# A change to a kernel

A Trainium2 kernel in raw Bass. Each change is traced through the code before it is run; then its result is given, and at the end why.

## The inputs

From the reference program:

~~~python
D_MODEL = 1024
BATCH = 1
SEQ = 512
DEPTH = 1
DEC_BATCH = 1
DEC_SEQ = 32
PAST_LEN = 256
CHUNK = 64
N_META = 16
ROPE_THETA = 500000.0
EPS = 1e-6
QBLOCK = 128
A_HEADS = 8
A_NOPE = 64
A_ROPE = 32
A_V = 64
A_QRANK = 256
A_KVRANK = 128
A_SCALE = (A_NOPE + A_ROPE) ** -0.5
B_HEADS = 8
B_HEAD_DIM = 64
B_ROT = B_HEAD_DIM // 4
B_SCALE = B_HEAD_DIM ** -0.5
IDX_HEADS = 8
IDX_DIM = 64
IDX_ROT = IDX_DIM // 4
IDX_TOPK = 256
IDX_W_SCALE = (IDX_HEADS * IDX_DIM) ** -0.5
PEER_HEADS = 8
PEER_DKEY = 128
N_KEYS = 128
N_EXPERTS = N_KEYS * N_KEYS
PEER_TOPK = 16
PEER_BLOCK = 256
IN_SPLITS = (A_QRANK, A_KVRANK, A_ROPE, B_HEADS * B_HEAD_DIM, B_HEAD_DIM, B_HEAD_DIM,
             IDX_HEADS * IDX_DIM, IDX_HEADS, IDX_DIM, D_MODEL, D_MODEL)
IN_COLS = A_QRANK + A_KVRANK + A_ROPE + B_HEADS * B_HEAD_DIM + 2 * B_HEAD_DIM + IDX_HEADS * IDX_DIM + IDX_HEADS + IDX_DIM + 2 * D_MODEL
kernel_name = 'hybrid_mla_dsa_peer_stream_step'
~~~

The reference program's inputs, by name, type and shape:

~~~text
x_prompt: float32 [1, 512, 1024]
x_sample: float32 [1, 32, 1024]
cache_a_latent: float32 [1, 1, 256, 128]
cache_a_kpe: float32 [1, 1, 256, 32]
cache_b_k: float32 [1, 1, 256, 64]
cache_b_v: float32 [1, 1, 256, 64]
cache_b_idx_k: float32 [1, 1, 256, 64]
meta_tokens: float32 [16, 1024]
ln1_g: float32 [1, 1024]
w_in: float32 [1, 1024, 3688]
a_q_norm_g: float32 [1, 256]
a_kv_norm_g: float32 [1, 128]
a_w_uq: float32 [1, 256, 768]
a_w_ukv: float32 [1, 128, 1024]
a_qk_g: float32 [1, 2, 96]
b_qk_g: float32 [1, 2, 64]
w_o_a: float32 [1, 512, 1024]
w_o_b: float32 [1, 512, 1024]
w_out: float32 [1, 1024, 1024]
ln2_g: float32 [1, 1024]
peer_wq: float32 [1, 1024, 1024]
peer_subkeys: float32 [1, 8, 2, 128, 64]
peer_u: float32 [1, 16384, 1024]
peer_v: float32 [1, 16384, 1024]
~~~

## The kernel

This version passes the check below. Parts that the changes do not touch are left out, as marked.

~~~python
import numpy as np
import concourse.bass as bass
from concourse import mybir
F32 = mybir.dt.float32
F32R = mybir.dt.float32r
BF16 = mybir.dt.bfloat16
U32 = mybir.dt.uint32
ALU = mybir.AluOpType
ACT = mybir.ActivationFunctionType
AX_X = mybir.AxisListType.X
P = 128
D = 1024
DC = D // P
SEQ, DEC, META, PAST = 512, 32, 16, 256
# ... lines 15 to 24 left out
H = 8
NOPE, ROPE, AV = 64, 32, 64
AQK = NOPE + ROPE
QRANK, KVRANK = 256, 128
HD = 64
# ... lines 30 to 41 left out
COLS = C_IW + H
PJ = COLS // 4
assert PJ * 4 == COLS and PJ <= 512
NKEY = 128
PH = 8
TOPE = 16
# ... lines 48 to 93 left out
def project(nc, io, m, sem):
    pl = Plan(nc, m.free)
# ... lines 96 to 106 left out
    pl = Plan(nc, m.ring + 2 * 4 * H * DEC)
# ... lines 108 to 119 left out
    ident = m.ident
# ... lines 121 to 128 left out
    with psum("ps_x", [P, DC, P]) as ps_x, psum("ps_pj", [P, 2, 512]) as ps_pj, \
# ... lines 130 to 135 left out
        s_step = sem("a_step")
# ... lines 137 to 155 left out
        s_qk = sem("a_qk")
# ... lines 157 to 169 left out
        before = {6: 5, 4: 6, 0: 4}
# ... lines 171 to 173 left out
        def _(sp):
            sp.dma_start(x2[0][0:DEC, :], io.x_sample[:, :]).then_inc(s_x[0], 16)
            sp.dma_start(x2[0][DEC:DEC + META, :], io.meta_tokens[:, :]).then_inc(s_x[0], 16)
            sp.dma_start(latc[:, :], io.lat_t[:, :]).then_inc(s_early, 16)
            sp.dma_start(w_ukv[:, :], io.w_ukv[:, :]).then_inc(s_early, 16)
            sp.dma_start(ln1[:, :], io.ln1[:, :]).then_inc(s_early, 16)
            sp.dma_start(gains[:, :], io.gains[:, :]).then_inc(s_early, 16)
            sp.dma_start(kpec[:, :, :], io.cache_kpe[:, :].rearrange("(a p) r -> p a r", p=P)).then_inc(s_early, 16)
            for c in range(4):
                sp.dma_start(w_tok[:, c, :, :], io.w_tok[c, :, :, :]).then_inc(s_win[c], 16)
            sp.dma_start(tabs[:, :, :], io.tabs[:, :, :]).then_inc(s_small, 16)
            sp.dma_start(qg[:, :], io.q_gain[:, :]).then_inc(s_small, 16)
            sp.dma_start(w_uq[:, :, :], io.w_uq[:, :, :]).then_inc(s_small, 16)
            sp.dma_start(x2[1][:, :], io.x_prompt[0:P, :]).then_inc(s_x[1], 16)
            for n, t in enumerate(FIRST):
                sp.wait_ge(s_norm, n + 1)
                buf = pr[n]
                for dst, c0, w in OUT_COLS:
# ... lines 192 to 194 left out
                    else:
                        sp.dma_start(io.new_s[dst][:, :], buf[0:DEC, c0:c0 + w]).then_inc(s_out[n], 16)
                        sp.dma_start(io.new_p[dst][0:META, :],
                                     buf[DEC:DEC + META, c0:c0 + w]).then_inc(s_out[n], 16)
            sp.wait_ge(s_out[0], 16 * 5 * 2)
            sp.wait_ge(s_out[1], 16 * 5)
        @block.gpsimd
        def _(pool):
            nc.gpsimd.memset(ident[:, :], 0.0).then_inc(s_ident, 1)
# ... lines 204 to 207 left out
        def _(act):
            act.dma_start(m.bik_at(KCACHE, PAST)[0:HD], io.bk_t[:, :]).then_inc(s_cache, 16)
            act.dma_start(m.bik_at(KCACHE, PAST)[HD:P], io.ik_t[:, :]).then_inc(s_cache, 16)
            for a in range(2):
                act.dma_start(m.vb_of(5 + a), io.cache_bv[P * a:P * (a + 1), :]).then_inc(s_cache, 16)
# ... lines 213 to 221 left out
            def tr_out(key):
                t, kind, g = key
# ... lines 224 to 250 left out
            def mm_out(t, kind):
                r = rows_of(t) if t < NT else P
                for j in range(2):
                    act.wait_ge(s_mm, mm_index[(t, kind, j)] + 1)
# ... lines 255 to 260 left out
                    else:
# ... lines 262 to 265 left out
                        nc.scalar.copy(m.va_of(t)[0:r, 4 * j:4 * j + 4, :], kv[:, :, NOPE:]).then_inc(s_mmc, 1)
# ... lines 267 to 303 left out
        def _(dve):
# ... lines 305 to 310 left out
            def x_scale(t):
                r, n = rows_of(t), nth[t]
                dve.wait_ge(s_x[n], 16 if t < 4 else 32)
                if n:
                    dve.wait_ge(s_xT, DC * n)
                step(v.tensor_tensor_reduce(out=xs[0:r, :], in0=x2[n][0:r, :], in1=x2[n][0:r, :],
                                            scale=1.0, scalar=0.0, op0=ALU.mult, op1=ALU.add,
                                            accum_out=stx[0:r, 0:1]), s_step)
                v.tensor_scalar(stx[:, 1:2], stx[:, 0:1], 1.0 / D, EPS, ALU.mult, ALU.add).then_inc(s_ms_x, 1)
                dve.wait_ge(s_rt_x, n + 1)
                step(v.reciprocal(stx[:, 3:4], stx[:, 2:3]), s_step)
                step(v.tensor_scalar(xs[0:r, :], x2[n][0:r, :], stx[0:r, 3:4], None, ALU.mult), s_xs)
# ... lines 323 to 387 left out
            def qk_norm(t):
# ... lines 389 to 419 left out
                if new:
                    tab = tabs[0:r, t, :]
                    rotate(q[:, :, NOPE:], tab[:, 0:ROPE], tab[:, ROPE:2 * ROPE], H, ROPE // 2).then_inc(s_qk, 1)
# ... lines 423 to 437 left out
        def _(pe):
            def x_transposes(t):
# ... lines 440 to 443 left out
                for c in range(DC):
                    nc.tensor.transpose(ps_x[:, c, 0:r], xs[0:r, P * c:P * (c + 1)],
                                        ident[0:r, 0:r]).then_inc(s_xT, 1)
# ... lines 447 to 458 left out
            def turn(key):
                t, kind, g = key
# ... lines 461 to 471 left out
                else:
                    pe.wait_ge(s_qk, turn_of[t] + 1)
# ... lines 474 to 519 left out
GROUP = 32
# ... lines 521 to 528 left out
KEEP = 32
# ... lines 530 to 532 left out
WRING = 4
UNITS = 3 * H
U = 2
PASSES = [(0, 1), (2,), (3,), (4,)]
NP = len(PASSES)
CHUNKS = 3 * DC + DC + 1 + PH + 2
# ... lines 539 to 546 left out
def first_block(i):
    return BLOCKS.index((i, 0))
# ... lines 549 to 564 left out
def ticks_at(b):
    p = b // SLOTS + 1
    if p >= NP:
# ... lines 568 to 571 left out
def places(nc, m):
    pl = Plan(nc, m.mid)
    m.buf_q = pl("bufq", [P, H, P])
    m.buf_b = pl("bufb", [P, H, P])
    m.free = pl.at
# ... lines 577 to 583 stand in the diff
    m.rel = pl("rel", [P, 2, KPROMPT])
    m.logit = pl("logit", [P, 2, KPROMPT])
    m.prob = pl("prob", [P, 2, KPROMPT])
    m.prob_t = pl("probT", [P, 2, 4, P])
    m.early = pl("early", [P, H, META])
    m.early_t = pl("earlyT", [P, P])
    m.best = pl("best", [P, 8])
    m.mx = pl("mx", [P, 2, 2])
    m.total = pl("total", [P, 2, H])
# ... lines 593 to 600 stand in the diff
    m.inv_n = pl("invn", [P, NSUMS])
    m.wch = [pl(f"wch{i}", [P, D]) for i in range(WRING)]
    m.sc = pl("sc", [P, GROUPS, PH2, 2, NKEY])
# ... lines 604 to 636 left out
    m.wide_mt = first("widemt", [P, DC, P + DEC])
    m.wide_sg = first("widesg", [P, 2, DC, P + DEC])
    assert first.at <= m.late
    first = Plan(nc, m.late)
    m.qh0 = first("qh0", [P, PH, DEC])
    m.sc0 = first("sc0", [P, 1, PH2, 2, NKEY])
    m.wide_h = first("wideh", [P, DC, P + DEC + META])
    m.key0 = first("key0", [P, 2, D])
    assert first.at <= m.cached, (first.at, m.cached)
def stream(nc, io, m, sem):
    vm, bias_a, bias_b, buf_q, buf_b, buf_h = m.vm, m.bias_a, m.bias_b, m.buf_q, m.buf_b, m.buf_h
    oab, qh, score = m.oab, m.qh, m.score
    rel, logit, prob = ([x[:, a, :] for a in range(2)] for x in (m.rel, m.logit, m.prob))
    prob_t = [m.prob_t[:, a, :, :] for a in range(2)]
    ln1, qg, px, pst, inv_n = m.ln1, m.qg, m.px, m.pst, m.inv_n
# ... lines 652 to 657 stand in the diff
    sq = m.rel[:, :, :].rearrange("p a k -> p (a k)")
    spin = m.logit[:, :, :].rearrange("p a k -> p (a k)")
    cq = m.prob[:, 0, 0:2 * P].rearrange("p (a k) -> p a k", a=2)
# ... lines 661 to 663 left out
    early, early_t, best, mx, total, inv, sg, part = m.early, m.early_t, m.best, m.mx, m.total, m.inv, m.sg, m.part
    xb, hrows, st, wch, sc, work, cand, top, val = m.xb, m.hrows, m.st, m.wch, m.sc, m.work, m.cand, m.top, m.val
# ... lines 666 to 669 left out
    qh0, sc0, wide_h, key0 = m.qh0, m.sc0, m.wide_h, m.key0
    hot = cand[:, :, :].rearrange("p h (i j) -> p (h i) j", i=TOPE)
    ident = m.ident
# ... lines 673 to 698 left out
    def keys(i):
        return META + P * (tile(i) + 1) if tile(i) < 4 else PAST + DEC
    def chunks(i):
        if tile(i) < 4:
            return [(META + P * j, P, j) for j in range(tile(i) + 1)]
        return [(0, P, 5), (P, P, 6), (PAST, DEC, 4)]
    def value(kind, h, r, j):
        return m.va_of(j)[0:r, h, :] if kind == "mla" else m.vb_of(j)[0:r, :]
# ... lines 707 to 711 left out
    def scored(i, u):
        q, nk = queries(i), keys(i)
# ... lines 714 to 719 stand in the diff
        q, nk = queries(i), keys(i)
        x = buf[0:q, 0:nk]
# ... lines 722 to 724 left out
    def heads_at(i):
        if i:
            return ps_f[:, 0:2, :].rearrange("p x (c k) -> p x c k", c=4)
        return ps_f[:, 2, 0:2 * 4 * DEC].rearrange("p (x c k) -> p x c k", x=2, c=4)
    def rows_at(i, c):
        return ps_f[:, c // 4, P * (c % 4):P * (c % 4) + P] if i else ps_f[:, 2, DEC * c:DEC * (c + 1)]
# ... lines 731 to 738 left out
    G_AT, Z_AT, O_AT, LN_AT, Q_AT = 0, 2 * DC, 3 * DC, 4 * DC, 4 * DC + 1
    ASKED = [PH2 * a + b for b in range(PH2) for a in range(GROUPS)]
# ... lines 741 to 748 stand in the diff
    def loads_of(p, j):
        return place[(p, j)] // WRING + 1
    def uses_of(p, j):
        n = place[(p, j)]
        return sum((j < K_AT and j != LN_AT) or j >= J_AT for _, j in loads[n % WRING:n + 1:WRING])
    def gate_at(p, k):
        n = 6 * len(PASSES[p])
        j, r = divmod(k, n)
        return (j, 0 if r == n // 3 else 1) if 0 <= j < DC and r in (n // 3, 2 * n // 3) else None
    def tanh_at(p, k):
        n = 6 * len(PASSES[p])
        j, r = divmod(k, n)
        return j if 0 <= j < DC and r == 2 * n // 3 + 1 else None
    psum = lambda name, shape: nc.psum_tensor(name, shape, F32)
    with psum("ps_h", [P, D]) as ps_h, psum("ps_v", [P, QD]) as ps_v, \
            psum("ps_f", [P, 5, 512]) as ps_f, nc.Block() as block:
# ... lines 765 to 770 stand in the diff
        s_xsn = sem("s_xsn")
        s_xt = sem("s_xt")
        s_ht = sem("s_ht")
# ... lines 774 to 785 left out
        s_pairc = sem("s_pairc")
        s_qk = sem("s_qk")
        s_qkt = sem("s_qkt")
        s_qkc = sem("s_qkc")
        s_new = sem("s_new")
        s_vm = sem("s_vm")
        s_x = [sem(f"s_x{a}") for a in range(2)]
        s_wl = [sem(f"s_wl{i}") for i in range(WRING)]
        s_wu = [sem(f"s_wu{i}") for i in range(WRING)]
        s_step = sem("s_step")
# ... lines 796 to 809 left out
        s_ot = sem("s_ot")
        s_otc = sem("s_otc")
        s_sig = sem("s_sig")
# ... lines 813 to 822 left out
        s_sc = sem("s_sc")
# ... lines 824 to 829 left out
        s_h = sem("s_h")
        s_xc = sem("s_xc")
# ... lines 832 to 841 left out
        def _(sp):
            def load(p, j, src, n=D):
                if place[(p, j)] >= WRING:
                    p0, j0 = loads[place[(p, j)] - WRING]
                    if j0 == LN_AT:
                        sp.wait_ge(s_xs, PASSES[p0][-1] + 1)
                    elif K_AT <= j0 < J_AT:
                        sp.wait_ge(s_key, blocks_through(p0) + 1)
                    else:
                        sp.wait_ge(s_wu[slot_of(p0, j0)], uses_of(p0, j0))
                sp.dma_start(wch[slot_of(p, j)][:, 0:n], src).then_inc(s_wl[slot_of(p, j)], 16)
            def load_gate(p, n):
                j, a = divmod(n, 2)
                load(p, G_AT + n, io.w_gate[DC * a + j, :, :, :].rearrange("p c k -> p (c k)"))
            def load_x(i):
                t = tile(i)
                if i >= 2:
                    sp.wait_ge(s_xc, first_block(i - 1))
                if t < 4:
                    sp.dma_start(xb[i % 2][:, :], io.x_prompt[P * t:P * (t + 1), :]).then_inc(s_x[i % 2], 16)
                else:
                    sp.dma_start(xb[i % 2][0:DEC, :], io.x_sample[:, :]).then_inc(s_x[i % 2], 16)
            for p, members in enumerate(PASSES):
                if p:
                    i, = members
                    t = tile(i)
                    sp.wait_ge(s_key, blocks_through(p - 1) + 1)
                    sp.dma_start(xin, io.x_prompt[P * t:P * (t + 1), :]).then_inc(s_xin, 16)
                    sp.wait_ge(s_av, 2 * H * i)
                    sp.dma_start(gains, io.gains[:, :]).then_inc(s_gt, 16)
# ... lines 872 to 895 stand in the diff
                for n in range(PH):
                    load(p, Q_AT + n, io.peer_wq[ASKED[n], :, :, :].rearrange("p c k -> p (c k)"))
                if p:
                    for r in range(2):
                        load(p, K_AT + r, io.keyb[r, :, :])
            for a in range(2):
                sp.wait_ge(s_out[a], 16 * GROUPS * ((NB + 1 - a) // 2))
            sp.wait_ge(s_new, 16 * 5 * (NP - 1))
        @block.gpsimd
        def _(pool):
# ... lines 906 to 911 stand in the diff
                    pool.wait_ge(s_pick, k // TOPE + 1)
                elif k == 0:
# ... lines 914 to 919 left out
                at = bass.IndirectOffsetOnAxis(ap=index[:, n % 2, k:k + 1].bitcast(U32), axis=0)
                pool.indirect_dma_start(rows[c % RING][:, :, :].rearrange("p a d -> p (a d)"), None,
# ... lines 922 to 937 stand in the diff
                    cols, deep = (512, 2) if c < 3 else (COLS - 3 * 512, DC)
                    w = use(p, J_AT + j)[:, 0:cols * deep].rearrange("p (c k) -> p c k", c=deep)
                    for b in range(deep):
                        k = 2 * (j % 4) + b
                        ins = nc.tensor.matmul(ps_f[:, 2 + c % 2, 0:cols], buf_h[:, k, :], w[:, b, :],
                                               start=(k == 0), stop=(k == DC - 1))
                    ins.then_inc(s_wu[slot_of(p, J_AT + j)], 1)
            def turn_latents(i):
                pe.wait_ge(s_latn, i - 1)
                for j, src in enumerate((pr[:, 0:P], pr[:, P:2 * P], pr[:, C_KV:C_KPE])):
                    ins = nc.tensor.transpose(ps_f[:, 4, P * j:P * (j + 1)], src, ident[:, :])
                ins.then_inc(s_lt, 1)
            def up(p, i):
                pe.wait_ge(s_ltc, i - 1)
                pe.wait_ge(s_prq, 4 * (i - 1))
                w = [use(p, U_AT + k) for k in range(2)]
                for j in range(2):
                    for k in range(2):
                        ins = nc.tensor.matmul(ps_f[:, 2 + j, 0:4 * AQK], cq[:, k, :], w[k][:, 4 * AQK * j:4 * AQK * (j + 1)],
# ... lines 957 to 962 stand in the diff
                ins.then_inc(s_wu[slot_of(p, V_AT)], 1)
            def turn_pairs(i):
                pe.wait_ge(s_norm, i - 1)
                pe.wait_ge(s_upc, 4 * (i - 1))
                for g in range(3):
                    for j, n in enumerate(range(4 * g, 4 * g + 4) if g < 2 else [H]):
                        ins = nc.tensor.transpose(ps_f[:, g, P * j:P * (j + 1)],
                                                  pr[:, C_B + 2 * HD * n:C_B + 2 * HD * (n + 1)], ident[:, :])
                    ins.then_inc(s_pair, 1)
            def turn_heads(i):
                pe.wait_ge(s_qk, i - 1)
                for bank, src, g in ((3, qf, 0), (4, qf, 1), (0, kf, 0), (1, kf, 1)):
                    if bank < 2:
                        pe.wait_ge(s_pairc, 3 * (i - 2) + bank + 1)
# ... lines 977 to 979 left out
            def scores(i, u):
                kind, h = unit(u)
                q, nk = queries(i), keys(i)
                if u == 0 and i >= 2:
                    pe.wait_ge(s_pairc, 3 * (i - 1))
# ... lines 985 to 1019 left out
            def turn_early(i, u):
# ... lines 1021 to 1023 left out
                nc.tensor.transpose(turned()[:, 0, :], early[:, :, :].rearrange("p h k -> p (h k)"),
                                    ident[:, :]).then_inc(s_pmt, 1)
            def values_early(i, u):
                e = earlies(i, u)
                pe.wait_ge(s_pmc, e + 1)
                nc.tensor.matmul(ps_f[:, 4, :], early_t[:, :], vm[:, e % 2, :], start=False, stop=True).then_inc(s_ave, 1)
            def values(i, u):
                kind, h = unit(u)
# ... lines 1032 to 1034 left out
                if h == 0:
# ... lines 1036 to 1038 left out
                    if i == 1 and kind == "mla":
                        pe.wait_ge(s_vm, 16 * 2 * H)
# ... lines 1041 to 1048 left out
            def turn_out(i):
                q = queries(i)
                pe.wait_ge(s_o, 2 * i + 2)
                for x in range(2):
                    for c in range(4):
                        ins = nc.tensor.transpose(heads_at(i)[:, x, c, 0:q], heads_of(i)[0:q, x, P * c:P * (c + 1)],
                                                  ident[0:q, 0:q])
                    ins.then_inc(s_ot, 1)
            def use(p, j):
                pe.wait_ge(s_wl[slot_of(p, j)], 16 * loads_of(p, j))
                return wch[slot_of(p, j)]
            def gate(p, j, a):
                n = width_of(p)
                if a == 0:
                    if DC * p + j:
                        pe.wait_ge(s_sig, DC * p + j)
                w = use(p, G_AT + 2 * j + a)[:, :].rearrange("p (c k) -> p c k", c=DC)
                for k in range(DC):
# ... lines 1067 to 1077 stand in the diff
                w = use(p, Z_AT + j)[:, :].rearrange("p (x c k) -> p x c k", x=2, c=4)
                for x in range(2):
                    for k in range(4):
                        ins = nc.tensor.matmul(blended(p, j)[:, x, :], w[:, x, k, :], ot_of(p)[:, x, k, 0:n],
                                               start=(k == 0), stop=(k == 3))
                ins.then_inc(s_wu[slot_of(p, Z_AT + j)], 1)
            def out(p, k):
                pe.wait_ge(s_mt, DC * (p + 1))
                w = use(p, O_AT + k)
# ... lines 1087 to 1095 left out
                ins.then_inc(s_wu[slot_of(p, O_AT + k)], 1)
# ... lines 1097 to 1104 left out
            def ask(p, n):
# ... lines 1106 to 1114 left out
                ins.then_inc(s_wu[slot_of(p, Q_AT + n)], 1)
            def key_scores(p, i, g, heads=range(PH2)):
                pe.wait_ge(s_qc, PH * p + GROUPS * (heads[-1] + 1))
                if heads[0]:
                    pe.wait_ge(s_sc, 1)
                if p:
                    w = [use(p, K_AT + r)[:, :].rearrange("p (h k) -> p h k", h=4) for r in range(2)]
                else:
                    pe.wait_ge(s_key0, 32)
# ... lines 1124 to 1131 left out
            def front(p):
                at, members = Ticks(p), PASSES[p]
                def due(k, lag, low=0):
                    w = (k - lag) // U
                    u = w % UNITS
                    return (members[w // UNITS], u) if k >= lag and (k - lag) % U == 0 and w < at.units and u >= low else None
                for k in range(-at.base, at.all):
                    x, i = k + START, members[0]
# ... lines 1140 to 1145 stand in the diff
                            turn_latents(i)
                        if x == 16:
                            up(p, i)
# ... lines 1149 to 1156 left out
                    if (x := due(k, 6, H)) and x[0] and x[1] % H == H - 1:
                        values_early(*x)
                    if x := due(k, 0):
# ... lines 1160 to 1167 stand in the diff
                    if at.mix <= k < at.mix + DC:
                        blend(p, k - at.mix)
# ... lines 1170 to 1172 left out
                    if k == at.rows:
                        for i in members:
# ... lines 1175 to 1179 left out
                    if k == at.key or k == at.key + 1:
                        for i in members:
# ... lines 1182 to 1185 left out
            def spread(n):
                i, g = BLOCKS[n]
                here = slice(GROUP * g, GROUP * (g + 1))
# ... lines 1189 to 1196 left out
                ins.then_inc(s_h, 1)
            def residual(n):
# ... lines 1199 to 1206 left out
                ins.then_inc(s_xc, 1)
# ... lines 1208 to 1217 left out
            for b in range(NCOL + LAG):
                if b % SLOTS == 0 and b // SLOTS + 1 < NP:
# ... lines 1220 to 1224 left out
                if b < NCOL:
                    for _ in range(ticks_at(b)):
                        next(ahead)
                    n = b // SG
                    if b % SG == SG - 1 and n + 1 < NB:
# ... lines 1230 to 1237 stand in the diff
                    act.wait_ge(s_mt, DC * p)
                last_w = J_AT + min(4 * c + 3, 12)
                act.wait_ge(s_wu[slot_of(p, last_w)], uses_of(p, last_w))
# ... lines 1241 to 1245 left out
            def latents_out(i):
                act.wait_ge(s_lt, i - 1)
                for j in range(2):
# ... lines 1249 to 1255 stand in the diff
                                   ps_f[:, 2 + j, 0:4 * AQK].rearrange("p (h c) -> p h c", h=4)).then_inc(s_upc, 1)
                for j in range(2):
                    kv = ps_f[:, j, :].rearrange("p (h c) -> p h c", h=4)
                    nc.scalar.copy(kf[:, 4 * j:4 * j + 4, 0:NOPE], kv[:, :, 0:NOPE])
                    nc.scalar.copy(m.va_of(tile(i))[:, 4 * j:4 * j + 4, :], kv[:, :, NOPE:]).then_inc(s_upc, 1)
# ... lines 1261 to 1263 left out
            def pairs_out(p, i):
                last_w = O_AT + DC - 1
                act.wait_ge(s_wu[slot_of(p - 1, last_w)], uses_of(p - 1, last_w))
                for g in range(3):
                    act.wait_ge(s_pair, 3 * (i - 2) + g + 1)
                    if g < 2:
                        nc.scalar.copy(buf_b[:, 4 * g:4 * g + 4, :],
                                       ps_f[:, g, :].rearrange("p (j k) -> p j k", j=4)).then_inc(s_pairc, 1)
                    else:
                        nc.scalar.copy(m.bik_at(META + P * tile(i), P), ps_f[:, 2, 0:P]).then_inc(s_pairc, 1)
            def heads_made(p, i):
                last_w = Z_AT + DC - 1
                act.wait_ge(s_wu[slot_of(p - 1, last_w)], uses_of(p - 1, last_w))
# ... lines 1277 to 1288 left out
            def exponential(i, u):
                kind, h = unit(u)
# ... lines 1291 to 1298 left out
                nc.scalar.activation(prob[a % 2][0:q, 0:nk], logit[a % 2][0:q, 0:nk], ACT.Exp,
                                     bias=mx[0:q, a % 2, 1:2], scale=A_SCALE if x == 0 else B_SCALE,
                                     accum_out=total[0:q, x, h:h + 1]).then_inc(s_prob, 1)
            def turned_out(i, u):
# ... lines 1303 to 1308 left out
                if i:
# ... lines 1310 to 1313 left out
                    nc.scalar.copy(early[:, u % H, :], prob[a % 2][:, 0:META]).then_inc(s_pm, 1)
# ... lines 1315 to 1325 left out
            def heads_out(p, i):
                q = queries(i)
                for x in range(2):
                    act.wait_ge(s_ot, 2 * i + (x + 1 if i else 2))
                    nc.scalar.copy(ot_of(p)[:, x, :, at_of(i)], heads_at(i)[:, x, :, 0:q]).then_inc(s_otc, 1)
# ... lines 1331 to 1339 stand in the diff
            def columns(p, i):
                q = queries(i)
                for j in range(2):
# ... lines 1343 to 1345 left out
                    else:
                        src = ps_f[:, 2, 4 * DEC * j:4 * DEC * (j + 1)].rearrange("p (c k) -> p c k", c=4)
                    nc.scalar.copy(h_of(p)[:, 4 * j:4 * j + 4, at_of(i)], src).then_inc(s_h2, 1)
            def asked(p, n):
                act.wait_ge(s_wu[slot_of(p, Q_AT + n)], uses_of(p, Q_AT + n))
# ... lines 1351 to 1353 left out
            def scores_out(i, g):
# ... lines 1355 to 1358 left out
                nc.scalar.copy(sc_of(i)[:, g, :, :, :].rearrange("p h a k -> p (h a k)"), ps_f[:, key_bank(i, g), :]
                               ).then_inc(s_sc, 1)
            def first_scores_out(h):
                act.wait_ge(s_key, h + 1)
                nc.scalar.copy(sc0[:, 0, h, :, :].rearrange("p a k -> p (a k)"),
                               ps_f[:, key_bank(0, 0), 2 * NKEY * h:2 * NKEY * (h + 1)]).then_inc(s_sc, 1)
            def front(p):
                at, members = Ticks(p), PASSES[p]
                def due(k, lag, low=0, high=UNITS):
                    w = (k - lag) // U
                    u = w % UNITS
                    here = k >= lag and (k - lag) % U == 0 and w < at.units and low <= u < high
                    return (members[w // UNITS], u) if here else None
                for k in range(-at.base, at.all):
                    x, i = k + START, members[0]
# ... lines 1374 to 1379 stand in the diff
                            root_latents(i)
                        if x == 14:
# ... lines 1382 to 1393 left out
                        turned_out(*x)
                    if x := due(k, 2, H):
# ... lines 1396 to 1403 stand in the diff
                    if k == at.res:
                        for i in members:
                            root(i)
                    if k == at.rows + 1:
                        for i in members:
# ... lines 1409 to 1415 left out
                    if k == at.key + 1 or k == at.key + 2:
                        for i in members:
# ... lines 1418 to 1427 left out
            def diagonals(c):
                s = c % KEEP
                act.wait_ge(s_arg, c // 2 + 1)
                nc.scalar.activation(tan[:, s:s + 2], arg[:, s:s + 2], ACT.Tanh, scale=TANH).then_inc(s_tan, 1)
                act.wait_ge(s_tan, c // 2 + 1)
                for j in range(2):
                    nc.scalar.activation(weight[:, s + j:s + j + 1], tan[:, s + j:s + j + 1], ACT.Identity,
                                         scale=lead[:, s + j:s + j + 1], bias=lead[:, s + j:s + j + 1]).then_inc(s_w, 1)
                for j in range(2):
# ... lines 1437 to 1439 left out
                    nc.scalar.activation(diag[:, (c + j) % DRING, :], sel[:, :], ACT.Copy,
                                         scale=weight[:, s + j:s + j + 1]).then_inc(s_diag, 1)
            def block_out(n):
# ... lines 1443 to 1447 left out
                act.wait_ge(s_yo, n + 1)
                t = tile(i)
# ... lines 1450 to 1462 stand in the diff
                first_softmax(h)
            for b in range(NCOL + LAG):
                if b % SLOTS == 0 and b // SLOTS + 1 < NP:
# ... lines 1466 to 1475 left out
                    block_out(b // SG - 1)
        @block.vector
# ... lines 1478 to 1500 stand in the diff
                for n, (lo, hi) in enumerate(((0, C_KV), (C_KV, C_KPE))):
                    step(v.tensor_tensor_reduce(out=sq[:, lo:hi], in0=pr[:, lo:hi], in1=pr[:, lo:hi], scale=1.0, scalar=0.0,
                                                op0=ALU.mult, op1=ALU.add, accum_out=pst[:, 0, n:n + 1]), s_step)
# ... lines 1504 to 1512 left out
            def pair_sums(i):
                dve.wait_ge(s_prq, 4 * (i - 1))
                v.tensor_tensor_reduce(out=sq[:, C_KPE:C_B], in0=pr[:, C_KPE:C_B], in1=pr[:, C_KPE:C_B], scale=1.0, scalar=0.0,
# ... lines 1516 to 1593 left out
            def logits(i, u):
                kind, h = unit(u)
# ... lines 1596 to 1604 left out
                step(v.tensor_tensor_reduce(out=shaped(i, logit[a % 2]), in0=scored(i, u), in1=bias, scale=1.0, scalar=NEG,
                                            op0=ALU.add, op1=ALU.max, accum_out=mx[0:q, a % 2, 0:1]), s_logit)
                v.tensor_scalar(mx[0:q, a % 2, 1:2], mx[0:q, a % 2, 0:1],
                                -(A_SCALE if kind == "mla" else B_SCALE), None, ALU.mult).then_inc(s_max, 1)
            def normalise(i, u):
                kind, _ = unit(u)
                q, x = queries(i), 0 if kind == "mla" else 1
# ... lines 1612 to 1616 left out
                if i >= 2:
                    dve.wait_ge(s_ot, 2 * i)
                step(v.tensor_tensor(heads_of(i)[0:q, x, :].rearrange("p (h c) -> p h c", h=H),
                                     ps_f[0:q, 4, :].rearrange("p (h c) -> p h c", h=H),
# ... lines 1621 to 1627 stand in the diff
                step(v.tensor_tensor(mt_of(p)[:, j, 0:n], part[:, 0, 0:n], part[:, 1, 0:n], ALU.add), s_mt)
            def residual(p, i):
                q = queries(i)
                x, sums = xb[i % 2], st[:, i % 2, :]
                dve.wait_ge(s_x[i % 2], 16 * (i // 2 + 1))
                if i >= 2:
                    dve.wait_ge(s_h, first_block(i - 1))
                last_w = O_AT + DC - 1
                dve.wait_ge(s_wu[slot_of(p, last_w)], uses_of(p, last_w))
# ... lines 1637 to 1646 left out
                v.tensor_scalar(sums[:, 1:2], sums[:, 0:1], 1.0 / D, EPS, ALU.mult, ALU.add).then_inc(s_ms, 1)
# ... lines 1648 to 1655 left out
            def front(p):
                at, members = Ticks(p), PASSES[p]
                def due(k, lag, low=0, high=UNITS):
                    w = (k - lag) // U
                    u = w % UNITS
                    here = k >= lag and (k - lag) % U == 0 and w < at.units and low <= u < high
                    return (members[w // UNITS], u) if here else None
                for k in range(-at.base, at.all):
                    x, i = k + START, members[0]
                    if k < 0:
                        if x == 2:
                            x_sum(i)
                        if x == 4:
# ... lines 1669 to 1674 stand in the diff
                            latent_norm(i)
                        if x == 16:
                            pair_sums(i)
# ... lines 1678 to 1719 left out
            def choose(n, part_no):
                i, g = BLOCKS[n]
                if part_no < 4:
                    h, a = part_no // 2, part_no % 2
                    if part_no == 0:
                        dve.wait_ge(s_sc, n + 2)
# ... lines 1726 to 1760 left out
            def first_choose(h):
                here = slice(TOPE * h, TOPE * (h + 1))
                dve.wait_ge(s_sc, h + 1)
# ... lines 1764 to 1789 left out
            def dot(c):
                n, k = c // SG, c % SG
                if k == 0:
                    dve.wait_ge(s_h, n + 1)
                dve.wait_ge(s_uv[c % RING], 16 * (c // RING + 1))
                u = rows[c % RING][:, 0, :]
                v.tensor_tensor_reduce(out=u, in0=u, in1=ps_h[:, :], scale=1.0, scalar=0.0, op0=ALU.mult, op1=ALU.add,
                                       accum_out=dots[:, c % KEEP:c % KEEP + 1]).then_inc(s_dot, 1)
# ... lines 1798 to 1832 left out
def hybrid_step(nc, io):
    m = Names()
    m.end = 229344
    pl = Plan(nc, BASE)
    m.ident = pl("ident", [P, P])
# ... lines 1838 to 1846 left out
    pl = Plan(nc, m.cached)
# ... lines 1848 to 1862 left out
    def va_of(t):
        return va[:, t, :, :] if t < 4 else va_c[:, t - 4, :, :]
    def vb_of(t):
# ... lines 1866 to 1871 stand in the diff
def rotary_tables():
    pos = np.concatenate([META + np.arange(SEQ), PAST + np.arange(DEC), np.arange(META)]).astype(np.float32)
# ... lines 1874 to 1883 left out
def lay_out(x):
# ... lines 1885 to 1897 left out
    w_o = np.stack([rows(a["w_o_a"][0]), rows(a["w_o_b"][0])])
    subkeys = a["peer_subkeys"][0]
    keyb = np.zeros((PH, 2, HD, 2, NKEY), np.float32)
# ... lines 1901 to 1930 left out
    io = Names()
# ... lines 1932 to 1936 left out
        io.__dict__[name] = t
# ... lines 1938 to 1940 left out
    io.y_prompt, io.y_sample = outs["y_prompt"], outs["y_sample"]
    io.new_p = [outs[f"new_p_{i}"] for i in range(5)]
    io.new_s = [outs[f"new_s_{i}"] for i in range(5)]
# ... lines 1944 to 1947 left out
~~~

## The check

Each version is built for the chip and then run in the instruction-level simulator with its race detector on. The run must end, and the outputs must be finite and agree with the reference within bounds. A version can fail by a data race, a semaphore race, a deadlock, NaN or inf, wrong values, a read of memory that it has not written, or a refusal by the build. The simulator fills memory that was never written with NaN and refuses most reads of bytes that still belong to an earlier tile.

## Change 1, to the kernel above

~~~diff
--- before.py
+++ after.py
@@ -577,7 +577,8 @@
     m.vm = pl("vm", [P, 2, H * AV])
     m.bias_a = pl("biasA", [P, KPROMPT])
     m.bias_b = pl("biasB", [P, KPROMPT])
-    m.buf_h = pl("bufh", [P, DC, P])
+    m.trio = pl("trio", [P, 3, D])
+    m.buf_h = m.trio[:, 0, :].rearrange("p (c k) -> p c k", c=DC)
     m.oab = pl("oab", [P, 2, H * AV])
     m.qh = pl("qh", [P, PH, P])
     m.score = pl("score", [P, KPROMPT])
@@ -593,8 +594,8 @@
     m.inv = pl("inv", [P, H])
     m.sg = pl("sg", [P, 2, DC, P])
     m.part = pl("part", [P, 2, P + DEC])
-    m.xb = [pl(f"xb{i}", [P, D]) for i in range(2)]
-    m.hrows = [pl(f"hrows{i}", [P, D]) for i in range(2)]
+    m.xb = [m.trio[:, 2, :], pl("xb1", [P, D])]
+    m.hrows = [m.trio[:, 1, :], pl("hrows1", [P, D])]
     m.st = pl("st", [P, 2, 4])
     m.px = pl("px", [P, 4])
     m.pst = pl("pst", [P, 3, NSUMS])
@@ -652,6 +653,8 @@
     pr = m.sg[:, :, :, :].rearrange("p a j k -> p (a j k)")[:, 0:COLS]
     pairs = pr[:, C_B:C_BV].rearrange("p (n k) -> p n k", n=NPAIR)
     xin = m.qh[:, :, :].rearrange("p h k -> p (h k)")
+    trio = m.trio[:, :, :].rearrange("p i (c k) -> p i c k", c=DC)
+    stage = m.qh[:, :, :].rearrange("p (s a i) k -> p s a (i k)", s=2, a=2)
     junk = m.oab[:, :, :].rearrange("p x c -> p (x c)")
     qf = junk[:, 0:H * AQK].rearrange("p (h c) -> p h c", h=H)
     kf = xin[:, 0:H * AQK].rearrange("p (h c) -> p h c", h=H)
@@ -714,6 +717,12 @@
         if wide(i):
             return ps_f[0:q, 0:2, 0:nk // 2]
         return ps_f[0:q, u % 2, 0:nk]
+    def raw(i, early=False):
+        return xin if not early else hrows[0] if i == 3 else xb[0]
+    def column_rows(i, early=False):
+        return trio[:, i - 2 if early else 0, :, :]
+    def nth_x(i, early=False):
+        return i - 1 if early or i == 2 else i + 1
     def earlies(i, u):
         return 2 * (i - 1) + (u - H) // H
     def shaped(i, buf):
@@ -741,8 +750,9 @@
     K_AT = Q_AT + PH
     J_AT = CHUNKS
     U_AT, V_AT = J_AT + 13, J_AT + 15
-    loads = [(p, j) for p in range(NP)
-             for j in (list(range(J_AT, V_AT + 1)) + list(range(CHUNKS)) if p else range(K_AT))]
+    loads = [(0, j) for j in range(K_AT)]
+    loads += [(p, j) for p in range(1, NP)
+              for j in list(range(J_AT, V_AT + 1)) + list(range(G_AT if p == 1 else Z_AT, CHUNKS))]
     place = {x: n for n, x in enumerate(loads)}
     def slot_of(p, j):
         return place[(p, j)] % WRING
@@ -765,6 +775,9 @@
         s_zero = sem("s_zero")
         s_key0 = sem("s_key0")
         s_xin = sem("s_xin")
+        s_half = sem("s_half")
+        s_keep = sem("s_keep")
+        s_sgl = sem("s_sgl")
         s_gt = sem("s_gt")
         s_msx = sem("s_msx")
         s_rtx = sem("s_rtx")
@@ -872,24 +885,58 @@
                     sp.dma_start(tab, io.tabs[:, t, :]).then_inc(s_gt, 16)
                     for n in range(13):
                         load(p, J_AT + n, io.w_row[n, :, :])
+                        if p == 1 and n == WRING - 1:
+                            sp.wait_ge(s_h, 1)
+                            sp.dma_start(raw(3, True), io.x_prompt[P * 2:P * 3, :]).then_inc(s_xin, 16)
+                            sp.wait_ge(s_xc, 1)
+                            sp.dma_start(raw(4, True), io.x_prompt[P * 3:P * 4, :]).then_inc(s_xin, 16)
                     for k in range(2):
                         load(p, U_AT + k, io.w_uq[:, k, :], H * AQK)
                     load(p, V_AT, io.w_ukv[:, :])
                     for n in range(WRING):
-                        load_gate(p, n)
+                        if p == 1:
+                            load_gate(p, n)
+                        else:
+                            load(p, Z_AT + n, io.w_o[n, :, :])
                     sp.wait_ge(s_norm, p)
                     for dst, c0, w in OUT_COLS:
                         sp.dma_start(io.new_p[dst][META + P * t:META + P * (t + 1), :], pr[:, c0:c0 + w]).then_inc(s_new, 16)
-                    load_x(i)
+                    if p >= 2:
+                        sp.wait_ge(s_new, 16 * 5 * p)
+                        sp.wait_ge(s_pairc, 3 * p)
+                        sp.wait_ge(s_qk, p)
+                        sp.wait_ge(s_keep, 16 * DC)
+                        sp.dma_start(sg[:, :, :, :], io.keep_g[p - 2, :, :, :, :]).then_inc(s_sgl, 16)
+                        load_x(i)
                 else:
                     for n in range(WRING):
                         load_gate(p, n)
                     for i in members:
                         load_x(i)
-                for n in range(WRING, 2 * DC):
-                    load_gate(p, n)
-                for j in range(DC):
-                    load(p, Z_AT + j, io.w_o[j, :, :])
+                    for r in range(2):
+                        sp.dma_start(key0[:, r, :], io.keyb[r, :, :]).then_inc(s_key0, 16)
+                if p == 0:
+                    for n in range(WRING, 2 * DC):
+                        load_gate(p, n)
+                    for j in range(DC):
+                        load(p, Z_AT + j, io.w_o[j, :, :])
+                if p == 1:
+                    for n in range(WRING, 2 * DC + DC):
+                        if n < 2 * DC:
+                            load_gate(p, n)
+                        else:
+                            load(p, Z_AT + n - 2 * DC, io.w_o[n - 2 * DC, :, :])
+                        if n % 2 == 1 and (n - 5) // 2 < DC:
+                            j = (n - 5) // 2
+                            sp.wait_ge(s_sig, DC * p + j + 1)
+                            sp.dma_start(io.keep_g[:, :, :, j, :].rearrange("i p a k -> p a i k"),
+                                         stage[:, j % 2, :, :].rearrange("p a (i k) -> p a i k", i=2)).then_inc(s_keep, 16)
+                        if n == 2 * DC + WRING - 1:
+                            sp.wait_ge(s_wu[slot_of(p, G_AT + 2 * DC - 1)], uses_of(p, G_AT + 2 * DC - 1))
+                            load_x(members[0])
+                if p >= 2:
+                    for j in range(WRING, DC):
+                        load(p, Z_AT + j, io.w_o[j, :, :])
                 for k in range(DC):
                     load(p, O_AT + k, io.w_out[k, :, :])
                 load(p, LN_AT, io.ln2[:, :])
@@ -906,6 +953,11 @@
             nc.gpsimd.memset(vm[:, :, :], 0.0).then_inc(s_zero, 1)
             nc.gpsimd.iota(num[:, :], [[1, TOPE]], base=0, channel_multiplier=0,
                            allow_small_or_imprecise_dtypes=True).then_inc(s_num, 1)
+            pool.wait_ge(s_zero, 1)
+            for h in range(H):
+                here, cols = slice(META * h, META * (h + 1)), slice(AV * h, AV * (h + 1))
+                pool.dma_start(vm[here, 0, cols], m.va_of(4)[DEC:DEC + META, h, :]).then_inc(s_vm, 16)
+                pool.dma_start(vm[here, 1, cols], m.vb_of(4)[DEC:DEC + META, :]).then_inc(s_vm, 16)
             for c in range(NCOL):
                 n, k = c // SG, c % SG
                 if n == 0 and k in (0, TOPE):
@@ -922,16 +974,20 @@
                                         io.peer_uv[:, :], at).then_inc(s_uv[c % RING], 16)
         @block.tensor
         def _(pe):
-            def turn_x(i):
-                pe.wait_ge(s_xsn, i - 1)
-                pe.wait_ge(s_sc, first_block(i) + 1)
+            def turn_x(i, early=False):
+                x = nth_x(i, early)
+                pe.wait_ge(s_xsn, x)
+                if early:
+                    pe.wait_ge(s_ht, 2 * (x - 1))
+                else:
+                    pe.wait_ge(s_sc, first_block(i) + 1)
                 for c in range(DC):
-                    ins = nc.tensor.transpose(rows_at(i, c), xin[:, P * c:P * (c + 1)], ident[:, :])
+                    ins = nc.tensor.transpose(rows_at(i, c), raw(i, early)[:, P * c:P * (c + 1)], ident[:, :])
                     if c % 4 == 3:
                         ins.then_inc(s_xt, 1)
             def projection(p, i, c, n):
                 if n == 0:
-                    pe.wait_ge(s_ht, 2 * (i - 1))
+                    pe.wait_ge(s_ht, 2 * nth_x(i))
                     if c >= 2:
                         pe.wait_ge(s_prq, 4 * (i - 2) + c - 1)
                 for j in (4 * c + 2 * n, 4 * c + 2 * n + 1) if c < 3 else (12,):
@@ -957,6 +1013,8 @@
                                                start=(k == 0), stop=(k == 1))
                         if j == 1:
                             ins.then_inc(s_wu[slot_of(p, U_AT + k)], 1)
+                if p == 1:
+                    pe.wait_ge(s_ht, 2 * nth_x(4, True))
                 w = use(p, V_AT)
                 for j in range(2):
                     ins = nc.tensor.matmul(ps_f[:, j, :], lat, w[:, 512 * j:512 * (j + 1)], start=True, stop=True)
@@ -1067,11 +1125,23 @@
                     ins = nc.tensor.matmul(gated(p)[:, a, :], w[:, k, :], h_of(p)[:, k, 0:n],
                                            start=(k == 0), stop=(k == DC - 1))
                 ins.then_inc(s_wu[slot_of(p, G_AT + 2 * j + a)], 1)
+            def gates_of_three(j, a):
+                if a == 0:
+                    if j == 0:
+                        pe.wait_ge(s_ht, 2 * nth_x(4, True))
+                    pe.wait_ge(s_sig, DC + j)
+                else:
+                    pe.wait_ge(s_half, j + 1)
+                w = use(1, G_AT + 2 * j + a)[:, :].rearrange("p (c k) -> p c k", c=DC)
+                for k in range(DC):
+                    ins = nc.tensor.matmul(ps_f[:, 3, 0:3 * P].rearrange("p (i k) -> p i k", i=3), w[:, k, :],
+                                           trio[:, :, k, :], start=(k == 0), stop=(k == DC - 1))
+                ins.then_inc(s_wu[slot_of(1, G_AT + 2 * j + a)], 1)
             def blend(p, j):
                 n = width_of(p)
                 if j == 0:
                     pe.wait_ge(s_otc, 2 * (PASSES[p][-1] + 1))
-                if j == 1:
+                if j == 1 and p < 2:
                     pe.wait_ge(s_sig, DC * (p + 1))
                 if j >= 2:
                     pe.wait_ge(s_mt, DC * p + j - 1)
@@ -1140,6 +1210,8 @@
                     if k < 0:
                         if x == 5:
                             turn_x(i)
+                        if p == 1 and x in (8, 11):
+                            turn_x(i + (x - 5) // 3, True)
                         if 7 <= x < 14:
                             projection(p, i, (x - 7) // 2, (x - 7) % 2)
                         if x == 13:
@@ -1160,8 +1232,10 @@
                         scores(*x)
                     if x := due(k, 3, H):
                         turn(*x)
-                    if x := gate_at(p, k):
+                    if p == 0 and (x := gate_at(p, k)):
                         gate(p, *x)
+                    if p == 1 and (x := gate_at(p, k)):
+                        gates_of_three(*x)
                     if k == at.turn:
                         for i in members:
                             turn_out(i)
@@ -1230,8 +1304,8 @@
                         spread(n + 1)
         @block.scalar
         def _(act):
-            def root_x(i):
-                act.wait_ge(s_msx, i - 1)
+            def root_x(i, early=False):
+                act.wait_ge(s_msx, nth_x(i, early))
                 nc.scalar.activation(px[:, 2:3], px[:, 1:2], ACT.Sqrt).then_inc(s_rtx, 1)
             def projected(p, i, c):
                 if c == 0:
@@ -1249,7 +1323,7 @@
                     nc.scalar.activation(cq[:, j, :], ps_f[:, 4, P * j:P * (j + 1)], ACT.Copy, scale=qg[:, j:j + 1])
                 nc.scalar.copy(lat, ps_f[:, 4, 2 * P:3 * P]).then_inc(s_ltc, 1)
             def up_out(p, i):
-                act.wait_ge(s_xt, 2 * (i - 1))
+                act.wait_ge(s_xt, 2 * nth_x(i))
                 act.wait_ge(s_wu[slot_of(p, V_AT)], uses_of(p, V_AT))
                 for j in range(2):
                     nc.scalar.copy(qf[:, 4 * j:4 * j + 4, :],
@@ -1331,9 +1405,16 @@
             def tanh_gates(p, j):
                 last_w = G_AT + 2 * j + 1
                 act.wait_ge(s_wu[slot_of(p, last_w)], uses_of(p, last_w))
-                if j == 0 and p:
-                    act.wait_ge(s_new, 16 * 5 * p)
                 nc.scalar.activation(sg_of(p)[:, :, j, 0:width_of(p)], gated(p), ACT.Tanh, scale=0.5).then_inc(s_sig, 1)
+            def tanh_of_three(j, a):
+                last_w = G_AT + 2 * j + a
+                act.wait_ge(s_wu[slot_of(1, last_w)], uses_of(1, last_w))
+                if j == 0 and a == 0:
+                    act.wait_ge(s_new, 16 * 5)
+                if j >= 2 and a == 0:
+                    act.wait_ge(s_keep, 16 * (j - 1))
+                nc.scalar.activation(sg[:, a, j, :], ps_f[:, 3, 0:P], ACT.Tanh, scale=0.5)
+                nc.scalar.activation(stage[:, j % 2, a, :], ps_f[:, 3, P:3 * P], ACT.Tanh, scale=0.5).then_inc(s_sig if a else s_half, 1)
             def root(i):
                 act.wait_ge(s_ms, i + 1)
                 nc.scalar.activation(st[:, i % 2, 2:3], st[:, i % 2, 1:2], ACT.Sqrt).then_inc(s_rt, 1)
@@ -1374,6 +1455,8 @@
                     if k < 0:
                         if x == 3:
                             root_x(i)
+                        if p == 1 and x in (6, 9):
+                            root_x(i + (x - 3) // 3, True)
                         if x in (9, 11, 13, 15):
                             projected(p, i, (x - 9) // 2)
                         if x == 11:
@@ -1396,8 +1479,10 @@
                         exponential(*x)
                     if x := due(k, 1, 0, H):
                         relu(*x)
-                    if (x := tanh_at(p, k)) is not None:
+                    if p == 0 and (x := tanh_at(p, k)) is not None:
                         tanh_gates(p, x)
+                    if p == 1 and (x := gate_at(p, k - 1)):
+                        tanh_of_three(*x)
                     if k == at.turn + 1:
                         for i in members:
                             heads_out(p, i)
@@ -1450,13 +1535,6 @@
                 for a in range(GROUPS):
                     dst = io.y_prompt[P * t + GROUP * g:P * t + GROUP * (g + 1), :] if t < 4 else io.y_sample[:, :]
                     act.dma_start(dst[:, QD * a:QD * (a + 1)], yo[GROUP * a:GROUP * (a + 1), n % 2, :]).then_inc(s_out[n % 2], 16)
-            act.wait_ge(s_zero, 1)
-            for h in range(H):
-                here, cols = slice(META * h, META * (h + 1)), slice(AV * h, AV * (h + 1))
-                act.dma_start(vm[here, 0, cols], m.va_of(4)[DEC:DEC + META, h, :]).then_inc(s_vm, 16)
-                act.dma_start(vm[here, 1, cols], m.vb_of(4)[DEC:DEC + META, :]).then_inc(s_vm, 16)
-            for r in range(2):
-                act.dma_start(key0[:, r, :], io.keyb[r, :, :]).then_inc(s_key0, 16)
             for _ in front(0):
                 pass
             for h in range(PH2):
@@ -1478,23 +1556,26 @@
         def _(dve):
             step = Chain(dve)
             v = nc.vector
-            def x_sum(i):
-                dve.wait_ge(s_xin, 16 * (i - 1))
-                dve.wait_ge(s_ot, 2 * i)
-                step(v.tensor_tensor_reduce(out=junk, in0=xin, in1=xin, scale=1.0, scalar=0.0, op0=ALU.mult, op1=ALU.add,
-                                            accum_out=px[:, 0:1]), s_step)
+            def x_sum(i, early=False):
+                dve.wait_ge(s_xin, 16 * nth_x(i, early))
+                if not early:
+                    dve.wait_ge(s_ot, 2 * i)
+                step(v.tensor_tensor_reduce(out=junk, in0=raw(i, early), in1=raw(i, early), scale=1.0, scalar=0.0, op0=ALU.mult,
+                                            op1=ALU.add, accum_out=px[:, 0:1]), s_step)
                 v.tensor_scalar(px[:, 1:2], px[:, 0:1], 1.0 / D, EPS, ALU.mult, ALU.add).then_inc(s_msx, 1)
-            def x_scale(i):
-                dve.wait_ge(s_rtx, i - 1)
+            def x_scale(i, early=False):
+                dve.wait_ge(s_rtx, nth_x(i, early))
                 step(v.reciprocal(px[:, 3:4], px[:, 2:3]), s_step)
-                step(v.tensor_scalar(xin, xin, px[:, 3:4], None, ALU.mult), s_xsn)
-            def x_columns(p, i):
+                step(v.tensor_scalar(raw(i, early), raw(i, early), px[:, 3:4], None, ALU.mult), s_xsn)
+            def x_columns(p, i, early=False):
                 if p >= 2:
                     last_w = Q_AT + PH - 1
                     dve.wait_ge(s_wu[slot_of(p - 1, last_w)], uses_of(p - 1, last_w))
+                if early:
+                    dve.wait_ge(s_xt, 2 * nth_x(i, early))
                 for j in range(2):
-                    dve.wait_ge(s_xt, 2 * (i - 2) + j + 1)
-                    v.tensor_tensor(buf_h[:, 4 * j:4 * j + 4, :], ps_f[:, j, :].rearrange("p (c k) -> p c k", c=4),
+                    dve.wait_ge(s_xt, 2 * nth_x(i, early) - 1 + j)
+                    v.tensor_tensor(column_rows(i, early)[:, 4 * j:4 * j + 4, :], ps_f[:, j, :].rearrange("p (c k) -> p c k", c=4),
                                     last(ln1[:, 4 * j:4 * j + 4], P), ALU.mult).then_inc(s_ht, 1)
             def latent_sums(i):
                 dve.wait_ge(s_prq, 4 * (i - 2) + 1)
@@ -1621,7 +1702,10 @@
                                      last(inv[0:q, :], AV), ALU.mult), s_o)
             def merged(p, j):
                 n = width_of(p)
-                dve.wait_ge(s_sig, DC * p + j + 1)
+                if p < 2:
+                    dve.wait_ge(s_sig, DC * p + j + 1)
+                else:
+                    dve.wait_ge(s_sgl, 16 * (p - 1))
                 dve.wait_ge(s_wu[slot_of(p, Z_AT + j)], uses_of(p, Z_AT + j))
                 step(v.scalar_tensor_tensor(out=part[:, :, 0:n], in0=sg_of(p)[:, :, j, 0:n], scalar=1.0,
                                             in1=blended(p, j), op0=ALU.add, op1=ALU.mult), s_step)
@@ -1669,6 +1753,12 @@
                             x_scale(i)
                         if x == 6:
                             x_columns(p, i)
+                        if p == 1 and x in (5, 8):
+                            x_sum(i + (x - 2) // 3, True)
+                        if p == 1 and x in (7, 10):
+                            x_scale(i + (x - 4) // 3, True)
+                        if p == 1 and x in (9, 12):
+                            x_columns(p, i + (x - 6) // 3, True)
                         if x == 10:
                             latent_sums(i)
                         if x == 12:
@@ -1866,6 +1956,7 @@
         return vb[:, t, :] if t < 4 else vb_c[:, t - 4, :]
     m.kt_of, m.bik_of, m.kt_at, m.bik_at, m.va_of, m.vb_of = kt_of, bik_of, kt_at, bik_at, va_of, vb_of
     sem = nc.alloc_semaphore
+    io.keep_g = nc.dram_tensor("keep_g", (2, P, 2, DC, P), F32, kind="Internal").ap()
     places(nc, m)
     project(nc, io, m, sem)
     stream(nc, io, m, sem)
~~~

### Trace

1. Hunks in order.
   - Buffers: `trio` [P,3,D] holds `buf_h`, `hrows[0]` and `xb[0]`. `stage` is a view of `qh`, the same bytes as `xin`. Helpers `raw`, `column_rows`, `nth_x` are added.
   - `loads`: passes 2 and 3 lose the gate chunks.
   - Semaphores `s_half`, `s_keep`, `s_sgl` are added.
   - SP: two early x loads on `s_xin`; keep DMAs from `stage` to `keep_g` on `s_keep`; reload of `sg` on `s_sgl`; `key0` loads moved here.
   - Pool: `vm` DMAs moved here.
   - PE: early `turn_x` (banks 0, 1), a wait in `up`, `gates_of_three` (bank 3).
   - ACT: early `root_x`, `tanh_of_three`; the old `vm` and `key0` issues removed.
   - DVE: early `x_sum`, `x_scale`, `x_columns`; `merged` waits `s_sgl` for p >= 2.
   - DRAM: `keep_g` (2,P,2,DC,P).

2. Space and views. `trio` takes 12 KiB, in place of `bufh`, `xb0` and `hrows0` at 4 KiB each, so the sum is unchanged. `stage` factors 8 as 2·2·2, giving [P,2,2,256]; the ACT output `stage[:, j % 2, a, :]` has 256 columns and so has `ps_f[:, 3, P:3 * P]`. The matmul output is 384 fp32, inside one bank. Shapes agree.

3. Numbering of x rows. i=2 gives 1, early 3 and 4 give 2 and 3, then i=3 gives 4 and i=4 gives 5. `x_columns` waits `2 * nth_x - 1 + j`: 1,2 first, then 3,4 and 5,6 (after the full pair), then 7,8 and 9,10. `projection` waits `s_ht` 2, 8, 10. The compute increments are consistent.

4. Can early columns overwrite rows still being transposed? For i=3, `raw` is `hrows[0]` and the columns go to `trio[:, 1]`, the same bytes. `dve.wait_ge(s_xt, 2 * nth_x(i, early))` demands all transposes of that tile, which closes it. Banks 0 and 1: early `turn_x` waits `s_ht` 2, then 4, and the V matmul waits 6. `junk`, also `qf`, is written by `up_out` only after `s_wu` of V, hence after `s_ht` 6.

5. Are `hrows[0]` and `xb[0]` free for the early loads? SP waits `s_h` 1 and `s_xc` 1, matching the existing reuse conditions `s_h, first_block(i - 1)` and `s_xc, first_block(i - 1)` with one block for i=0. Later, `load_x(members[0])` follows the `s_wu` of the last gate, so `trio[2]` has been consumed. Could SP's `s_xc` wait starve `J_AT + 4`, which PE needs at x=9? That depends on `ticks_at` and the place of `residual(0)` in the PE loop; both are left out, so no deadlock is claimed.

6. The count on `s_xin`. SP issues `sp.dma_start(xin, ...).then_inc(s_xin, 16)` for i=2, then gains, tab, four loads, `sp.wait_ge(s_h, 1)` and the load of `raw(3, True)`, also `s_xin` += 16. DVE's `x_sum(2)` waits `s_xin` >= 16. Does anything make the first DMA complete before the second is issued? The four loads wait for uses of pass-0 Q chunks, and `s_h` 1 comes from block 0's spread; neither depends on `s_xin` or on `x_sum(2)`. So both DMAs can be in flight while the wait is for 16. The Trainium skill's page on DMA bandwidth and descriptors says that a DMA's sixteen increments come from engines finishing separately, and that two in-flight DMAs sharing a semaphore can satisfy a wait before the earlier one has landed. Being on SP's one queue gives no completion order. Nothing printed closes this: the wait for 16 can be met by the wrong increments.

7. The same question for x=2 and x=3. The third load waits `s_xc` 1 only, not completion of the second, so `x_sum(3, early)` at 32 is open too unless an omitted line supplies an order; `s_xc` is a pass-0 block event. The old code had one `s_xin` DMA per pass, and the next one followed `s_key` of the previous pass, which depended on the earlier use.

8. `s_keep` in `tanh_of_three`. j=0: SP waits `s_sig` 9, DMA 0. j=1: `s_sig` 10, DMA 1. At j=2 ACT waits `s_keep` >= 16 before rewriting `stage[:, 0]`. DMA 1 is issued after `s_sig` 10 and gate loads, which wait on `s_wu` only. DMA 0 need not be complete by then, so increments of DMA 1 can fill the 16. Middle j=5: the wait is 64, while DMA 4 may be in flight beside DMA 3. This is the same fault on a second semaphore. The untouched code uses `s_x[i % 2]`, `s_wl[slot]` and `s_uv[c % RING]`, one per slot in flight.

9. End of pass 1. ACT's last `s_keep` wait is 96 (j=7), so DMAs 6 and 7 have no waiter until SP's `sp.wait_ge(s_keep, 16 * DC)` in pass 2. `stage` is `qh`, whose query rows are presumably written by `asked(1, n)`; its body is left out. As `s_keep` is new and `asked` is unchanged, no wait on it can stand there. A data race on `qh` is likely, but later in the run.

10. Gate handshake. `gates_of_three` a=0 waits `s_sig` 8+j, a=1 waits `s_half` j+1; tanh a=0 raises `s_half` and a=1 raises `s_sig`. First j=0: 8, then 1. Last j=7: 15, then 8, ending at 16, the value `blend` needs at j=1. ACT runs one tick after each gate. Bank 3 alternates correctly.

11. Weight ring. `loads` for pass 1 runs J, U, V, G, Z, O; SP issues gates 0..3, then n=4..23, in that order. For p >= 2, Z 0..3, then 4..7. Keep DMAs at n=5,7,...,19 give j=0..7, and the gates needed for each are already issued. No stall shows here.

12. Reload. `keep_g` is read after `s_keep` 128, the complete total. `sg` shares bytes with `pr`; SP first waits `s_new`, `s_pairc` 3p and `s_qk` p. `merged` waits `s_sgl` 16, then 32, the second DMA following work that consumed the first. Sound.

13. Moved DMAs. Pool waits `s_zero` 1 before `vm`; readers wait the full 16·2·H. `key0` readers wait the full 32. Removing ACT's `s_zero` wait drops no other printed dependency.

14. Weighing. The earliest fault is `s_xin` >= 16 with a second, unordered DMA on the same semaphore; `s_keep` repeats it, and the `qh` overwrite comes afterwards. The doubt is whether the simulator orders completions on one queue, which the Trainium skill denies for the chip. The forecast is a semaphore race.

Verdict before the run: it fails with a semaphore race (chance of passing: 21 in 100).

### Result

The version failed with a semaphore race.

~~~text
SemaphoreRace: DVE (I-13914) waits for semaphore $136 s_xin >= 16, which can be met by SP (I-901) (incremented it to 16) and also by SP (I-916) (incremented it to 48): on hardware the wait may pass after either.
~~~

## Trying a fix

Step 6 found the fault: I-901 loads `xin`, and 48 belongs to I-916, the `raw(4, True)` load. SP must await 16, then 32, before the early loads, keeping the counts. Step 8's `s_keep` needs likewise; step 9's `stage` reads must finish before later weight loads.

~~~diff
--- before.py
+++ after.py
@@ -888,6 +888,8 @@
                         if p == 1 and n == WRING - 1:
                             sp.wait_ge(s_h, 1)
+                            sp.wait_ge(s_xin, 16)
                             sp.dma_start(raw(3, True), io.x_prompt[P * 2:P * 3, :]).then_inc(s_xin, 16)
                             sp.wait_ge(s_xc, 1)
+                            sp.wait_ge(s_xin, 32)
                             sp.dma_start(raw(4, True), io.x_prompt[P * 3:P * 4, :]).then_inc(s_xin, 16)
                     for k in range(2):
@@ -930,4 +932,6 @@
                             j = (n - 5) // 2
                             sp.wait_ge(s_sig, DC * p + j + 1)
+                            if j:
+                                sp.wait_ge(s_keep, 16 * j)
                             sp.dma_start(io.keep_g[:, :, :, j, :].rearrange("i p a k -> p a i k"),
                                          stage[:, j % 2, :, :].rearrange("p a (i k) -> p a i k", i=2)).then_inc(s_keep, 16)
@@ -935,4 +939,5 @@
                             sp.wait_ge(s_wu[slot_of(p, G_AT + 2 * DC - 1)], uses_of(p, G_AT + 2 * DC - 1))
                             load_x(members[0])
+                            sp.wait_ge(s_keep, 16 * DC)
                 if p >= 2:
                     for j in range(WRING, DC):
~~~

Each new load or keep DMA is issued only after the earlier total has landed, so no later increment can fill an earlier wait. The wait for 128 precedes the Q loads, so `asked` likely cannot overwrite `stage` early. SP waits only for DMAs it has already issued, so these waits add no cycle. The remaining risk is a hidden hazard in a left-out bank or buffer user; passing is more likely than not. Chance of passing: 73 in 100.

The patched version passed the check.

The pass confirms that the waits on `s_xin` remove the race; the patch was not run on a chip, and no run tested the `s_keep` hunks alone. It cures the fault but adds more order than needed: the early x loads, and the keep DMAs of the two `stage` slots, no longer overlap. "SP must await" is too strong, since a semaphore per load would serve. "must finish before later weight loads" is false: `stage` needs only its reads done before it is rewritten.

## Why change 1 failed

The Trainium skill's DMA page gives the rule: a DMA's engines post their increments separately, so two DMAs in flight on one semaphore can fill a wait before the earlier one has landed.

Before the change, `s_xin` had one load per pass, waited at `16 * (i - 1)`, and the next load followed `s_key` of the previous pass, hence that wait.

A chip could therefore be harmed: `x_sum` may read stale `xin`. No run on a chip shows how often.

The trace in hindsight. The forecast was right, and step 6 decided it. Step 6 spoke of the second load, while the message names the third, which, as step 7 says, is not held for the completion of the load before it either.

Step 9 is false in "A data race on `qh` is likely". The keep DMAs only read `stage`. `asked` follows the use of Q chunks that SP loads later on the same queue, also over 128 partitions, and within one queue of one DMA engine a later write comes after an earlier read. Step 14 repeats the claim in "the `qh` overwrite comes afterwards". Step 9 also leaned on the left-out body of `asked`. The patched version awaits all the keep DMAs before the Q loads, so its pass does not test this.

Step 8's `s_keep` fault is real on the code and is removed in the patched version, though no message shows it. The pass also settles step 5's open stall for the simulator.

To carry over. When several DMAs count on one semaphore and some wait asks for less than their total, whether the semaphore is old or new, check that each earlier wait must pass, or the DMAs it counts must have landed, before the next DMA on that semaphore can be issued; otherwise add that order or use one semaphore per DMA in flight.
